# A change to a kernel

A Trainium2 kernel in Tile. Each change is traced through the code before it is run; then its result is given, and at the end why.

## The inputs

From the reference program:

~~~python
D_MODEL = 1024
BATCH = 1
SEQ = 1024
DEPTH = 1
CHUNK = 64
Q_BLOCK = 128
SB_HEAD_DIM = 64
SB_HEADS = D_MODEL // 128
SB_WIDTH = SB_HEADS * SB_HEAD_DIM
SSM_WIDTH = D_MODEL // 2
SSM_GROUP = 16
SSM_GROUPS = SSM_WIDTH // SSM_GROUP
SSM_STATE = 64
N_MEM = 256
XA_HEADS = 4
XA_HEAD_DIM = D_MODEL // XA_HEADS
D_FF = 11 * D_MODEL // 4
CONV_WIDTH = 3
RMS_EPS = 1e-6
IN_WIDTH = 3 * SB_WIDTH + SSM_WIDTH + 2 * D_MODEL
kernel_name = "hybrid_stickbreak_s5_memxattn_convffn"
_drawn_inputs = setup_inputs
def setup_inputs(seed: int = 0) -> dict:
    key = jax.random.key(seed)
    ks = jax.random.split(key, 32)
    L, D, G, P, C = DEPTH, D_MODEL, SSM_GROUPS, SSM_STATE, SSM_GROUP
    gain = lambda k: 1.0 + _normal(k, (L, D), 0.05)
    return {
        "x": _normal(ks[0], (BATCH, SEQ, D), 1.0),
        "mem": _normal(ks[1], (BATCH, N_MEM, D), 1.0),
        "norm_mix_pre": gain(ks[2]),
        "norm_mix_post": gain(ks[3]),
        "w_in": _normal(ks[4], (L, D, IN_WIDTH), D ** -0.5),
        "b_gate": _normal(ks[5], (L, 2 * D), 0.01),
        "ssm_a_re": -0.5 + _normal(ks[6], (L, G, P), 0.01),
        "ssm_a_im": jnp.pi * jnp.arange(P, dtype=jnp.float32)[None, None, :] + _normal(ks[7], (L, G, P), 0.01),
        "ssm_log_dt": jax.random.uniform(ks[8], (L, G), jnp.float32, math.log(1e-3), math.log(1e-1)),
        "ssm_b_re": _normal(ks[9], (L, G, P, C), (2 * C) ** -0.5),
        "ssm_b_im": _normal(ks[10], (L, G, P, C), (2 * C) ** -0.5),
        "ssm_c_re": _normal(ks[11], (L, G, C, P), (2 * P) ** -0.5),
        "ssm_c_im": _normal(ks[12], (L, G, C, P), (2 * P) ** -0.5),
        "ssm_d": _normal(ks[13], (L, SSM_WIDTH), 1.0),
        "ssm_w_glu": _normal(ks[14], (L, SSM_WIDTH, SSM_WIDTH), SSM_WIDTH ** -0.5),
        "ssm_b_glu": _normal(ks[15], (L, SSM_WIDTH), 0.01),
        "w_branch_attn": _normal(ks[16], (L, SB_WIDTH, D), SB_WIDTH ** -0.5),
        "w_branch_ssm": _normal(ks[17], (L, SSM_WIDTH, D), SSM_WIDTH ** -0.5),
        "w_out": _normal(ks[18], (L, D, D), D ** -0.5),
        "norm_xa_pre": gain(ks[19]),
        "norm_xa_post": gain(ks[20]),
        "norm_mem": gain(ks[21]),
        "xa_wq": _normal(ks[22], (L, D, D), D ** -0.5),
        "xa_wk": _normal(ks[23], (L, D, D), D ** -0.5),
        "xa_wv": _normal(ks[24], (L, D, D), D ** -0.5),
        "xa_wo": _normal(ks[25], (L, D, D), D ** -0.5),
        "norm_ffn_pre": gain(ks[26]),
        "norm_ffn_post": gain(ks[27]),
        "ffn_w_up": _normal(ks[28], (L, D, 2 * D_FF), D ** -0.5),
        "ffn_conv_w": _normal(ks[29], (L, CONV_WIDTH, 2 * D_FF), CONV_WIDTH ** -0.5),
        "ffn_conv_b": _normal(ks[30], (L, 2 * D_FF), 0.01),
        "ffn_w_down": _normal(ks[31], (L, D_FF, D), D_FF ** -0.5),
    }
def setup_inputs(seed=0):
    import zlib
    import numpy as np
    out = dict(_drawn_inputs(seed))
    spreads = {}
    factors = {'b_gate': 8.0,
     'ssm_a_re': 64.0,
     'ssm_b_re': 3.708,
     'ssm_b_im': 3.676,
     'ssm_c_re': 3.647,
     'ssm_c_im': 3.682,
     'ssm_b_glu': 33.472,
     'ffn_conv_b': 7.978}
    for name, (base, spread) in spreads.items():
        noise = np.random.default_rng([zlib.crc32(name.encode()), seed]).standard_normal(out[name].shape)
        drawn = base * np.exp(spread * noise) if base else spread * noise
        out[name] = __import__('jax').numpy.asarray(drawn.astype(out[name].dtype))
    for name, factor in factors.items():
        out[name] = (out[name] * factor).astype(out[name].dtype)
    return out
~~~

## The kernel

This version passes the check below. Parts that the changes do not touch are left out, as marked.

~~~python
# ... lines 1 to 3 stand in the diff
import concourse.tile as tile
from concourse import mybir
from concourse.masks import make_identity
from concourse._compat import with_exitstack
F32 = mybir.dt.float32
F32R = mybir.dt.float32r
BF16 = mybir.dt.bfloat16
AF = mybir.ActivationFunctionType
ALU = mybir.AluOpType
AX = mybir.AxisListType
PSUM = bass.MemoryType.PSUM
DRAM = bass.MemoryType.DRAM
P = 128
S = 1024
D = 1024
KT = D // P
NF = 22
EPS = 1e-6
NEG = -1e30
WS = 2
LEAD = 5
AHEAD = 8
EARLY_SSM = (10, 12, 14)
EARLY_ATT = ((15, 1), (3, 5), (7, 13), (2, 4, 6))
TWO_PI = 2.0 * math.pi
PI_CLAMP = 3.1415925
MAGIC = 12582912.0
CW1 = 6.28125
CW2 = 0.0019350051879882812
CW3 = TWO_PI - CW1 - CW2
def bc(ap, axis, shape):
    return ap.unsqueeze(axis).to_broadcast(shape)
@with_exitstack
def kernel_body(ctx: ExitStack, tc: tile.TileContext, a: dict, out: bass.AP, dbg=None):
    nc = tc.nc
    V, G, C, T = nc.vector, nc.gpsimd, nc.scalar, nc.tensor
    dma = nc.sync.dma_start
    const = ctx.enter_context(tc.tile_pool(name="const", bufs=1, side="left"))
    wpool = ctx.enter_context(tc.tile_pool(name="wpool", bufs=6, side="left"))
    dpool = ctx.enter_context(tc.tile_pool(name="dpool", bufs=1, space=DRAM))
    ha = ctx.enter_context(tc.tile_pool(name="ha", bufs=4, side="left"))
# ... lines 45 to 50 stand in the diff
    x1_d = dpool.tile([KT, P, D], F32, name="x1_d")
    x2_d = dpool.tile([KT, P, D], F32, name="x2_d")
    sd = [dpool.tile([7, P, 512], F32, name=f"sd{q}") for q in range(NF // 2)]
    td = [dpool.tile([4, P, 512], F32, name=f"td{q}") for q in range(NF // 2)]
    ident = const.tile([P, P], F32, name="ident")
    make_identity(nc, ident)
    identb = const.tile([P, P], BF16, name="identb")
    V.tensor_copy(identb, ident)
    maskb = const.tile([P, P], BF16, name="maskb")
    G.memset(maskb, 0.0)
    G.affine_select(
        out=maskb, in_=maskb, compare_op=ALU.is_gt, fill=NEG, base=0,
        pattern=[[-1, P]], channel_multiplier=1,
    )
    zcol = const.tile([P, 1], F32, name="zcol")
    G.memset(zcol, 0.0)
    mhalf = const.tile([P, 1], F32, name="mhalf")
    G.memset(mhalf, -0.5)
    bgate = const.tile([P, 16], F32, name="bgate")
    bglu = const.tile([P, 4], F32, name="bglu")
    psum = {}
    @contextmanager
    def banks(**tags):
        outer = dict(psum)
        with tc.tile_pool(name="ps_" + "_".join(tags), bufs=1, space=PSUM, reuse_waits="tile") as pool:
            psum.clear()
            psum.update({t: (pool, w, n) for t, (w, n) in tags.items()})
            yield
        psum.clear()
        psum.update(outer)
    def ps(tag):
        pool, w, n = psum[tag]
        return pool.tile([P, w], F32, tag=tag, name="ps_" + tag, bufs=n)
    def four(tag):
        if psum[tag][1] == 512:
            return [ps(tag) for _ in range(4)]
        t = [ps(tag), ps(tag)]
        return [t[0][:, :512], t[0][:, 512:], t[1][:, :512], t[1][:, 512:]]
    class Halves:
        def __init__(self, tag):
            self.tag, self.rest = tag, []
        def __call__(self):
            if not self.rest:
                t = ps(self.tag)
                self.rest = [t[:, 512:], t[:, :512]]
            return self.rest.pop()
    def f(ap):
        return ap.bitcast(F32)
    def wload(src, n=1024, lo=None):
        ws = wpool.tile([P, 1024], F32, tag="ws", name="ws", bufs=WS)
        wl = wpool.tile([P, 1024], F32R, tag="w", name="wl")
        wh = wpool.tile([P, 1024], F32R, tag="w", name="wh")
        dma(ws[:, :n], src)
        C.copy(wh[:, :n], ws[:, :n])
        if lo == "dma":
            C.mul(wl[:, :n], ws[:, :n], -1.0)
            G.dma_start(wl[:, :n], src, accum_op=ALU.add)
            return wh, wl
        (lo or V).tensor_tensor(wl[:, :n], ws[:, :n], f(wh[:, :n]), op=ALU.subtract)
        return wh, wl
    def mm3(acc, sh, sl, mh, ml, first, last):
        T.matmul(acc, sh, mh, start=first, stop=False)
        T.matmul(acc, sh, ml, start=False, stop=False)
        T.matmul(acc, sl, mh, start=False, stop=last)
    def split(dh, dl, src, lo=None):
        C.copy(dh, src)
        (lo or V).tensor_tensor(dl, src, f(dh), op=ALU.subtract)
    def projT_steps(acc, w, nk, hsl):
        wh, wl = w
        for k in range(nk):
            mh, ml = hsl(k)
            mm3(acc, wh[:, k * P:(k + 1) * P], wl[:, k * P:(k + 1) * P], mh, ml, k == 0, k == nk - 1)
            yield
    def projT(acc, w, nk, hsl):
        drain(projT_steps(acc, w, nk, hsl))
    def projN_steps(acc, chunks, stat, lo=None, order=None, have=None):
        have = {} if have is None else have
        order = order or range(len(chunks))
        for c in order:
            if c not in have:
                have[c] = wload(chunks[c], lo=lo)
            wh, wl = have[c]
            for k2 in range(2):
                k = 2 * c + k2
                for i in range(len(acc)):
                    sh, sl = stat(i, k)
                    mm3(acc[i], sh, sl, wh[:, k2 * 512:(k2 + 1) * 512], wl[:, k2 * 512:(k2 + 1) * 512],
                        c == order[0] and k2 == 0, c == order[-1] and k2 == 1)
                    yield
    def projN(acc, chunks, stat, lo=None):
        for _ in projN_steps(acc, chunks, stat, lo):
            pass
        return acc
    class Fill:
        def __init__(self, steps, count, slots):
            self.steps, self.rate, self.due = steps, count / slots, 0.0
        def __call__(self, slots=1):
            self.due += self.rate * slots
            while self.due >= 1.0:
                self.due -= 1.0
                next(self.steps, None)
    def pump(steps, n=1):
        for _ in range(n):
            next(steps, None)
    def drain(steps):
        for _ in steps:
            pass
# ... lines 158 to 165 left out
        G.tensor_tensor(o, r, mhalf, op=ALU.pow)
# ... lines 167 to 169 left out
        C.activation(xn, xt, AF.Square, accum_out=ss[:, 0:1])
        r = rstd_of(pool, ss)
        V.scalar_tensor_tensor(xn, xt, r, gain, op0=ALU.mult, op1=ALU.mult)
# ... lines 173 to 186 left out
    def h_hi(k, sl):
        return hT[0][k // 4][:, k % 4, sl]
    def h_lo(k, sl):
        return hT[1][k // 4][:, k % 4, sl]
    ra = ExitStack()
    ra.enter_context(banks(m=(512, 4), f=(512, 4)))
    pa = ra.enter_context(tc.tile_pool(name="pa", bufs=1, side="right"))
    r0 = ExitStack()
    p0 = r0.enter_context(tc.tile_pool(name="p0", bufs=1, side="right", reuse_waits="tile"))
# ... lines 196 to 204 left out
    def v_quad(qd, lo=None):
        acc = four("f")
# ... lines 207 to 213 left out
    drain(v_quad(0))
    def gate_early(gi, pool, tag, bufs, lo=G):
        w = wload(a["w_in_T"][8 + gi], lo=lo)
        for h in range(2):
            sl = slice(h * 512, (h + 1) * 512)
            acc = ps("f")
            yield from projT_steps(acc, w, KT, lambda k, sl=sl: (h_hi(k, sl), h_lo(k, sl)))
            gt = pool.tile([P, 512], F32, tag=tag, name="glog", bufs=bufs)
            C.activation(gt, acc, AF.Identity, bias=bgate[:, gi:gi + 1])
            dma(g_d[gi][:, sl], gt)
    U = [pa.tile([P, 8, 8, 16], F32, tag="uy", name=f"U{i}", bufs=4) for i in range(4)]
    def u_half(uh):
        acc = projN(four("mf"[uh]), [a["w_in_N"][1, c] for c in range(4)],
                    lambda i, k: (h_hi(k, slice(4 * uh + i, S, 8)), h_lo(k, slice(4 * uh + i, S, 8))))
# ... lines 228 to 233 left out
    pq = rp.enter_context(tc.tile_pool(name="pq", bufs=1, side="right", reuse_waits="tile"))
# ... lines 235 to 250 left out
    G.tensor_tensor(dt, ec, ldt, op=ALU.pow)
    V.tensor_tensor(xr, a_re, dt, op=ALU.mult)
    V.tensor_scalar(xr8, xr, 8.0, None, op0=ALU.mult)
    G.tensor_tensor(mag, ec, xr, op=ALU.pow)
    G.tensor_tensor(rho, ec, xr8, op=ALU.pow)
# ... lines 256 to 261 left out
    V.tensor_scalar(nq, nq, MAGIC, None, op0=ALU.add)
# ... lines 263 to 292 left out
    V.tensor_tensor(den, a_re, a_re, op=ALU.mult)
    V.tensor_tensor(t32, a_im, a_im, op=ALU.mult)
    V.tensor_tensor(den, den, t32, op=ALU.add)
    V.reciprocal(inv, den)
    V.tensor_tensor(cr, nr, a_re, op=ALU.mult)
    V.tensor_tensor(t32, ni, a_im, op=ALU.mult)
    V.tensor_tensor(cr, cr, t32, op=ALU.add)
    V.tensor_tensor(cr, cr, inv, op=ALU.mult)
    V.tensor_tensor(ci, ni, a_re, op=ALU.mult)
    V.tensor_tensor(t32, nr, a_im, op=ALU.mult)
    V.tensor_tensor(ci, ci, t32, op=ALU.subtract)
    V.tensor_tensor(ci, ci, inv, op=ALU.mult)
# ... lines 305 to 313 left out
    V.tensor_scalar(tx2, b2, sg, None, op0=ALU.mult)
    V.tensor_tensor(X, b1, crb, op=ALU.mult)
    V.tensor_tensor(tx, tx2, cib, op=ALU.mult)
    V.tensor_tensor(X, X, tx, op=ALU.add)
    V.tensor_tensor(Xs, tx2, crb, op=ALU.mult)
    V.tensor_tensor(tx, b1, cib, op=ALU.mult)
    V.tensor_tensor(Xs, Xs, tx, op=ALU.subtract)
# ... lines 321 to 374 left out
    def ssm_front(o, q, fill):
# ... lines 376 to 385 left out
        C.copy(E1, ev)
        C.copy(E2[:, :, 0, :], ev[:, :, 1, :])
# ... lines 388 to 394 left out
        V.tensor_tensor(F1, prb, y1b, op=ALU.mult)
        G.tensor_tensor(tq1, pib, y2b, op=ALU.mult)
        V.tensor_tensor(F1, F1, tq1, op=ALU.add)
        V.tensor_tensor(F2, prb, y2b, op=ALU.mult)
        G.tensor_tensor(tq2, pib, y1b, op=ALU.mult)
        G.tensor_tensor(F2, F2, tq2, op=ALU.subtract)
        fill(2)
        u_ps = ps("m")
        for j in range(4):
            T.transpose(u_ps[:, j * P:(j + 1) * P], U[o][:, 4 * q + j].rearrange("p m c -> p (m c)"), ident)
        Ug = pb.tile([P, 4, P], F32, tag="Ug", name="Ug", bufs=2)
        C.copy(Ug, u_ps.rearrange("p (g j) -> p g j", g=4))
        fill(2)
        b_ps, bs_ps = ps("m"), ps("m")
        for j in range(4):
            T.matmul(b_ps[:, j * P:(j + 1) * P], E1[:, j].rearrange("p h n -> p (h n)"), Ug[:, j],
                     start=True, stop=True)
            T.matmul(bs_ps[:, j * P:(j + 1) * P], E2[:, j].rearrange("p h n -> p (h n)"), Ug[:, j],
# ... lines 413 to 419 left out
        G.tensor_tensor(bp, bp, bt, op=ALU.add)
        r = pb.tile(s3, F32, tag="r", name="r")
        for j in range(4):
            V.tensor_tensor_scan(r[:, j], rho[:, g0 + 4 * q + j:g0 + 4 * q + j + 1].to_broadcast([P, P]),
                                 bp[:, j], 0.0, op0=ALU.mult, op1=ALU.add)
        rc = pb.tile(s3, F32, tag="rc", name="rc", bufs=2)
        rsn = pb.tile(s3, F32, tag="rsn", name="rsn", bufs=2)
        G.memset(rc[:, :, 0:1], 0.0)
        G.memset(rsn[:, :, 0:1], 0.0)
        V.tensor_tensor(rc[:, :, 1:P], r[:, :, 0:P - 1], cq[:, :, 0:P - 1], op=ALU.mult)
        G.tensor_tensor(rsn[:, :, 1:P], r[:, :, 0:P - 1], sq[:, :, 0:P - 1], op=ALU.mult)
        return Ug, rc, rsn, F1, F2
    def ssm_back(o, q, fill, Ug, rc, rsn, F1, F2):
        Tt, y8 = octets[o][3:]
        y_ps = ps("m")
        for j in range(4):
            yo = y_ps[:, j * P:(j + 1) * P]
            T.matmul(yo, Ug[:, j], Tt[:, :, 4 * q + j, :], start=True, stop=False)
            T.matmul(yo, rc[:, j], F1[:, j].rearrange("p m c -> p (m c)"), start=False, stop=False)
            T.matmul(yo, rsn[:, j], F2[:, j].rearrange("p m c -> p (m c)"), start=False, stop=True)
            fill()
        C.activation(y8[:, :, 4 * q:4 * q + 4, :].rearrange("p t g c -> p g t c"),
                     y_ps.rearrange("p (g t c) -> p g t c", g=4, t=8), AF.Gelu_apprx_tanh)
        if q == 0:
            return
        yT.append(pa.tile([P, S], F32, tag="uy", name=f"yT{o}", bufs=4))
        yv = yT[o].rearrange("p (j t) -> p t j", t=8)
        for h in range(2):
            yt_ps = ps("m")
            for t in range(4):
                T.transpose(yt_ps[:, t * P:(t + 1) * P], y8[:, 4 * h + t].rearrange("p g c -> p (g c)"), ident)
            C.copy(yv[:, 4 * h:4 * h + 4, :], yt_ps.rearrange("p (t j) -> p t j", t=4))
    def ssm_fill():
        yield from v_quad(1, lo=V)
        for gi in EARLY_SSM:
            yield from gate_early(gi, pa, "vt", 1, lo=V)
    steps = ssm_fill()
    fill = Fill(steps, 32 + 16 * len(EARLY_SSM), 66)
    pend = []
    for n in range(8):
        if n % 2 == 0:
            ssm_setup(n // 2)
        pend.append((n // 2, n % 2, fill, *ssm_front(n // 2, n % 2, fill)))
        if len(pend) == 2:
            ssm_back(*pend.pop(0))
    ssm_back(*pend.pop(0))
    drain(steps)
    rs.close()
    rg = ExitStack()
    pg = rg.enter_context(tc.tile_pool(name="pg", bufs=1, side="right", reuse_waits="tile"))
    yh = [pg.tile([P, S], F32R, name=f"yh{i}") for i in range(4)]
    yl = [pg.tile([P, S], F32R, name=f"yl{i}") for i in range(4)]
    for i in range(4):
        split(yh[i], yl[i], yT[i])
    for m in range(4):
        w = wload(a["w_glu_T"][m], 512)
        og = pg.tile([P, S], F32, tag="og", name="og", bufs=2)
        for h in range(2):
            sl = slice(h * 512, (h + 1) * 512)
            acc = ps("f")
            projT(acc, w, 4, lambda k: (yh[k][:, sl], yl[k][:, sl]))
            C.activation(og[:, sl], acc, AF.Sigmoid, bias=bglu[:, m:m + 1])
            G.tensor_tensor(og[:, sl], og[:, sl], yT[m][:, sl], op=ALU.mult)
        dma(os_d[m], og)
# ... lines 484 to 609 stand in the diff
    pm = rm.enter_context(tc.tile_pool(name="pm", bufs=1, side="right", reuse_waits="tile"))
    mg = [pm.tile([P, S], F32, name=f"mg{i}") for i in range(KT)]
    rc_ = ExitStack()
    pc = rc_.enter_context(tc.tile_pool(name="pc", bufs=2, side="right", reuse_waits="tile"))
    gates, branch = {}, {}
    early = EARLY_SSM + sum(EARLY_ATT, ())
    def gate(br, d):
        gi = (8 if br == 0 else 0) + d
        if gi in early:
            gates[br, d] = gt = pc.tile([P, S], F32, tag="gt", name="gt", bufs=3)
            dma(gt, g_d[gi])
            C.activation(gt, gt, AF.Sigmoid)
            return
        w = wload(a["w_in_T"][8 + gi])
        gates[br, d] = gt = pc.tile([P, S], F32, tag="gt", name="gt", bufs=3)
        for h in range(2):
            sl = slice(h * 512, (h + 1) * 512)
            acc = ps("f")
            projT(acc, w, KT, lambda k: (h_hi(k, sl), h_lo(k, sl)))
            C.activation(gt[:, sl], acc, AF.Sigmoid, bias=bgate[:, gi:gi + 1])
    def branch_in(br):
        oh, ol = [], []
# ... lines 632 to 637 stand in the diff
            oh.append(th)
            ol.append(tl)
        branch[br] = oh, ol
    def merge(br, d):
        oh, ol = branch[br]
        w = wload(a[("w_bs_T", "w_ba_T")[br]][d], 512)
        gt = gates[br, d]
        for h in range(2):
            sl = slice(h * 512, (h + 1) * 512)
            acc = ps("f")
            projT(acc, w, 4, lambda k: (oh[k][:, sl], ol[k][:, sl]))
            if br == 0:
                V.tensor_tensor(mg[d][:, sl], acc, gt[:, sl], op=ALU.mult)
            else:
                V.tensor_tensor(gt[:, sl], acc, gt[:, sl], op=ALU.mult)
                G.tensor_tensor(mg[d][:, sl], mg[d][:, sl], gt[:, sl], op=ALU.add)
    memT = pc.tile([P, 2, KT, 256], F32R, name="memT", bufs=1)
    def mem_norm():
        gme = gain_row(pc, "g_mem")
        for t in range(2):
            xt = pc.tile([P, D], F32, tag="o32", name="xm")
            dma(xt, a["mem"][t * P:(t + 1) * P, :])
            xn = pc.tile([P, D], F32, tag="o32", name="xmn")
            norm_T(pc, "t", xt, xn, gme,
                   lambda kk: (memT[:, 0, 4 * kk:4 * kk + 4, t * P:(t + 1) * P],
                               memT[:, 1, 4 * kk:4 * kk + 4, t * P:(t + 1) * P]))
    def mem_k(m):
        w = wload(a["xa_wk_T"][m])
        acc = ps("t")[:, :256]
        projT(acc, w, KT, lambda k: (memT[:, 0, k, :], memT[:, 1, k, :]))
        kt32 = pc.tile([P, 512], F32, tag="kv", name="kt32")
        C.copy(kt32[:, :256], acc)
        dma(mk_d[:, m, :], kt32[:, :256])
    def mem_v(dh):
        acc = [ps("t"), ps("t")]
        for _ in projN_steps(acc, [a["xa_wv_N"][dh, c] for c in range(4)],
                             lambda i, k: (memT[:, 0, k, i * P:(i + 1) * P], memT[:, 1, k, i * P:(i + 1) * P])):
            yield
        for i in range(2):
            v32 = pc.tile([P, 512], F32, tag="kv", name="mv32")
            C.copy(v32, acc[i])
            dma(mv_d[:, i, dh * 512:(dh + 1) * 512], v32)
    gate(0, 0)
    branch_in(0)
    mem_norm()
    gate(0, 1)
    for br in range(2):
        for d in range(KT):
            if d + 2 < KT:
                gate(br, d + 2)
            elif br == 0:
                gate(1, d + 2 - KT)
            merge(br, d)
            if br == 0:
                mem_k(d)
            else:
                if d % 4 == 0:
                    vs = mem_v(d // 4)
                pump(vs, 4 if d % 4 < 3 else 99)
        if br == 0:
            branch_in(1)
    rc_.close()
    hb = ctx.enter_context(tc.tile_pool(name="hb", bufs=4, side="left", reuse_waits="tile"))
    mT = []
    for h in range(2):
        mh = hb.tile([P, KT, 512], F32R, tag="hb", name=f"mh{h}")
        ml = hb.tile([P, KT, 512], F32R, tag="hb", name=f"ml{h}")
        for d in range(KT):
            split(mh[:, d], ml[:, d], mg[d][:, h * 512:(h + 1) * 512])
        mT.append((mh, ml))
    rm.close()
    rps = ExitStack()
    rps.enter_context(banks(m=(512, 6), t=(512, 2)))
    class OutProj:
        def __init__(self, pool, h, oT_, wname, xres, gpost, gpre, xout, put):
            self.__dict__.update(locals())
            self.xn = {}
            self.ys = [pool.tile([P, D], F32, tag="y", name="y", bufs=4) for _ in range(4)]
            self.ss = [pool.tile([P, 2], F32, tag="ss2", name="ss2", bufs=8) for _ in range(4)]
        def steps(self, dh, acc, tiles=range(4), lo=G, order=None, have=None):
            tiles = list(tiles)
            yield from projN_steps(acc, [a[self.wname][dh, c] for c in range(4)],
                                   lambda i, k: (self.oT_[0][:, k, tiles[i] * P:(tiles[i] + 1) * P],
                                                 self.oT_[1][:, k, tiles[i] * P:(tiles[i] + 1) * P]),
                                   lo=lo, order=order, have=have)
            for n, i in enumerate(tiles):
# ... lines 724 to 726 left out
        def mm(self, dh, acc, tiles=range(4), lo=G):
            drain(self.steps(dh, acc, tiles, lo))
# ... lines 729 to 750 left out
    p5 = r5.enter_context(tc.tile_pool(name="p5", bufs=1, side="right", reuse_waits="tile"))
# ... lines 752 to 754 left out
    def mix_out(h):
        def put(i, kk, tp):
            split(*(d[:, 4 * kk:4 * kk + 4, i * P:(i + 1) * P] for d in h2[h]), tp)
# ... lines 758 to 767 left out
        for dst, src in ((mk, mk_d), (mv, mv_d)):
# ... lines 769 to 778 left out
    for _ in range(7):
        pump(fin)
        pump(st, 3)
    drain(st)
    drain(fin)
    st = m1.steps(1, four("m"))
    for _ in range(4):
        pump(st, 6)
        pump(ml)
    drain(st)
# ... lines 789 to 799 left out
    for _ in range(6):
        pump(fin)
        pump(st, 4)
    drain(fin)
    drain(st)
    r5.close()
    rps.close()
    rps.enter_context(banks(m=(512, 4), a=(512, 3), t=(512, 1)))
    r6 = ExitStack()
    p6 = r6.enter_context(tc.tile_pool(name="p6", bufs=1, side="right", reuse_waits="tile"))
# ... lines 810 to 812 left out
    p6a = r6a.enter_context(tc.tile_pool(name="p6a", bufs=1, side="right", reuse_waits="tile"))
    have, yu, su, lows, again = {}, {}, {}, {}, [0]
    def wo_chunk(x):
# ... lines 816 to 823 left out
        ws = wpool.tile([P, 1024], F32, tag="ws", name="ws", bufs=WS)
        wl = wpool.tile([P, 1024], F32R, tag="w", name="wl")
        wh = wpool.tile([P, 1024], F32R, tag="w", name="wh")
# ... lines 827 to 830 left out
    def unit(u, tag, plan):
        yu[u] = [p6.tile([P, D], F32, tag="y", name="y", bufs=4) for _ in range(2)]
        su[u] = [p6.tile([P, 2], F32, tag="ss2", name="ss2", bufs=8) for _ in range(2)]
        seq = [(dh, c) for dh, *chunks in plan for c in chunks]
        for n, (dh, c) in enumerate(seq):
# ... lines 836 to 842 left out
            wh, wl = have[dh, c]
# ... lines 844 to 856 left out
        dh, acc = out_of[u]
        ysl = yu[u][i][:, dh * 512:(dh + 1) * 512]
        C.activation(ysl, acc[i], AF.Square, accum_out=su[u][i][:, dh:dh + 1])
# ... lines 860 to 867 left out
        V.scalar_tensor_tensor(y, y, r, xr, op0=ALU.mult, op1=ALU.add)
# ... lines 869 to 871 left out
        C.activation(xr, y, AF.Square, accum_out=ss[:, 0:1])
        yield
        r = rstd_of(p6, ss)
        V.scalar_tensor_tensor(xr, y, r, gfp, op0=ALU.mult, op1=ALU.mult)
# ... lines 876 to 888 left out
        V.reduce_max(mx, sc, axis=AX.X)
# ... lines 890 to 895 left out
        V.tensor_tensor(pt, pt, bc(sm, 2, s3), op=ALU.mult)
# ... lines 897 to 917 left out
    pend = []
    steps = iter(())
    for n, (h, hd, tp) in enumerate((h, hd, tp) for h in range(2) for hd in range(4) for tp in range(2)):
        if n % 4 == 0:
            drain(steps)
            steps = xa_q(*ahead[n]) if n in ahead else unit(0, "m", ((0, 0, 1, 2, 3), (1, 0, 1, 2, 3)))
            fill = Fill(steps, 32, 16)
# ... lines 925 to 929 left out
    drain(steps)
    r6a.close()
    rps.close()
    rps.enter_context(banks(p=(512, 6), t=(512, 2)))
    p6b = r6.enter_context(tc.tile_pool(name="p6b", bufs=1, side="right", reuse_waits="tile"))
# ... lines 935 to 949 left out
    def hi(name, u, src):
        C.copy(hl(name, u)[0], src)
    def low(name, u, src):
        h_, l_ = hl(name, u)
        V.tensor_tensor(l_, src, f(h_), op=ALU.subtract)
# ... lines 955 to 967 left out
        V.tensor_tensor(t3, r11, tp0, op=ALU.subtract)
        tp1 = flip(u, i, 1)
        V.tensor_tensor(r, tp1, r, op=ALU.add)
        V.tensor_tensor(t, r, r11, op=ALU.subtract)
# ... lines 972 to 977 left out
        V.tensor_tensor(s4, f(ah), t, op=ALU.subtract)
        low("S2", u, t)
        yield
        V.tensor_tensor(s4, s4, f(al), op=ALU.add)
# ... lines 982 to 993 left out
    by_hand.enter_context(tc.manual_schedule(engines={mybir.EngineType.PE}))
    def both(u):
        gs = [rows(u, 0), rows(u, 1)]
        for _ in range(4):
            for g in gs:
                pump(g)
    def paced(st, *work):
        for n, go in work:
            pump(st, n)
            go()
        drain(st)
    BACK, ON = (1, 1, 2, 3, 0), (0, 0, 1, 2, 3)
    paced(unit(1, "p", (BACK, ON)), (1, lambda: both(0)), (13, lambda: drain(turn(0, 0))), (4, lambda: drain(turn(0, 1))))
# ... lines 1007 to 1009 left out
    paced(unit(2, "p", (BACK, ON)), (1, lambda: both(1)), (13, lambda: drain(turn(1, 0))), (4, lambda: drain(turn(1, 1))))
    operand(ha, "ha", "S4")
    class Pair:
        def __init__(self, p):
            self.p, self.t = p, {}
            self.wv = None
        def load_g(self):
            self.wg = wpool.tile([P, 1024], F32, tag="ws", name="wg", bufs=WS)
# ... lines 1018 to 1024 left out
        def add(self, name, x, y):
# ... lines 1026 to 1047 left out
        def operand(self, prod):
# ... lines 1049 to 1059 left out
            if prod == 5:
                src = self.add("1", self.wv[:, lo_], self.wg[:, lo_])
            elif prod == 6:
                src = self.add("2", self.wv[:, hi_], self.t["1"])
            elif prod == 7:
                src = self.add("3", self.wv[:, hi_], self.wv[:, lo_])
            else:
                if self.p == 0:
                    t2 = f(ops[0, 6])
                    src = self.add("4", self.add("4a", self.wg[:, hi_], t2[:, 0]), t2[:, 1])
                else:
                    src = self.add("4", self.wg[:, hi_], self.t["2"])
# ... lines 1072 to 1089 left out
    def product(p, prod, cols=FULL):
# ... lines 1091 to 1094 left out
        acc = whole[:, cols]
        alone = prod in (1, 2, 5) or (p, prod) == (0, 4)
        for k in range(4):
            ks = slice(k * P, (k + 1) * P)
            T.matmul(acc, bm[:, 0, ks], q[:, 0, k, cols], start=alone and k == 0, stop=False,
                     skip_group_check=True)
# ... lines 1101 to 1106 left out
        src = acc.rearrange("p (c t) -> p c t", t=P)
# ... lines 1108 to 1122 left out
    drain(turn(2, 0))
    pump(st, 4)
    drain(turn(2, 1))
# ... lines 1126 to 1130 left out
    drain(pairs[0].first(1, 2))
    pump(st, 4)
    drain(pairs[0].first(5, 6))
# ... lines 1134 to 1136 left out
    drain(st)
    uu = ha.tile([P, 4, S], F32, tag="ha", name="uu")
    tail = ExitStack()
    tail.enter_context(tc.manual_schedule(engines={mybir.EngineType.Activation, mybir.EngineType.DVE}))
# ... lines 1141 to 1150 left out
    drain(last37)
# ... lines 1152 to 1154 left out
    drain(g0)
    product(0, 3, PART[0])
    drain(g1)
    product(0, 7, PART[0])
    drain(turn(3, 0))
# ... lines 1160 to 1170 left out
    drain(st)
# ... lines 1172 to 1174 left out
        V.tensor_tensor(block(0, right, b), block(0, right, b), block(1, right, b), op=ALU.add)
# ... lines 1176 to 1178 left out
    p7 = r7.enter_context(tc.tile_pool(name="p7", bufs=1, side="right", reuse_waits="tile"))
# ... lines 1180 to 1198 left out
        C.activation(c, place(p, right), AF.Identity, bias=cw[:, 3, n:n + 1], scale=cw[:, 2, n:n + 1])
# ... lines 1200 to 1207 left out
        V.tensor_tensor(g, g, conv.pop((p, 1)), op=ALU.mult)
    def keep(dst, x, y, op):
        t = p7.tile([P, 512], F32, tag="st", name="st", bufs=5)
        V.tensor_tensor(t, x, y, op=op)
        dma(dst, t)
        return t
    def down_left(q, part):
# ... lines 1215 to 1222 left out
        else:
            s2 = keep(sd[q][5], st_.pop(q), g0[:, h0], ALU.subtract)
# ... lines 1225 to 1274 left out
    def load2():
        prod, q = steps2[len(raws)]
        n = len(raws)
        raw = (p7.tile([P, 2, 512], F32, tag="wv", name="raw") if n == 2 else
               wpool.tile([P, 2, 512], F32, tag="ws" if n < 2 else "w", name="raw", bufs=WS if n < 2 else 6))
# ... lines 1280 to 1284 left out
    def ring_add():
        if len(ring) < 6:
            pool, tag = ((ha, "ha"), (hb, "hb"))[len(ring) in (2, 3, 5)]
            ring.append(pool.tile([P, 2, 2, 2, 512], F32R, tag=tag, name="dn"))
# ... lines 1289 to 1297 left out
        for _ in range(2):
            if len(raws) < min(len(steps2), i + AHEAD + 4, 10 if i < 4 else 999):
                load2()
        for _ in range(2):
# ... lines 1302 to 1321 left out
    rps.enter_context(banks(d=(512, 8)))
    bank_b = [ps("d") for _ in range(4)]
    bank_a = [ps("d") for _ in range(4)]
    for _ in range(6):
# ... lines 1326 to 1339 left out
        for sl in ((slice(0, D),) if t < KT - 1 else (h0, h1)):
# ... lines 1341 to 1353 left out
    i2, t0 = 0, None
    for prod in (2, 1, 5, 6, 3, 7):
        acc = bank_b if prod in (2, 5, 3) else bank_a
        for k in range(NF // 2):
# ... lines 1358 to 1368 left out
            elif i2 == 4:
# ... lines 1370 to 1372 left out
                p8 = r8.enter_context(tc.tile_pool(name="p8", bufs=1, side="right", reuse_waits="tile"))
# ... lines 1374 to 1390 left out
        if prod == 3:
            t0 = tail0()
    drain(t0)
# ... lines 1394 to 1421 left out
    for dst, src in (("g_mix_pre", "norm_mix_pre"), ("g_mix_post", "norm_mix_post"), ("g_xa_pre", "norm_xa_pre"),
                     ("g_xa_post", "norm_xa_post"), ("g_mem", "norm_mem"), ("g_ffn_pre", "norm_ffn_pre"),
                     ("g_ffn_post", "norm_ffn_post")):
        o[dst] = i[src]
    w = i["w_in"]
    o["w_in_T"] = _tile_T(cat([w[:, 0:1024], w[:, 2048:4096]], 1))
# ... lines 1428 to 1463 left out
~~~

## The check

Each version is built for the chip and then run in the instruction-level simulator with its race detector on. The run must end, and the outputs must be finite and agree with the reference within bounds. A version can fail by a data race, a semaphore race, a deadlock, NaN or inf, wrong values, a read of memory that it has not written, or a refusal by the build. The simulator fills memory that was never written with NaN and refuses most reads of bytes that still belong to an earlier tile. Tile gives a tile its slot at its first write; tiles of one tag take their slots in the order in which the code first writes them, while other ready work may be reordered; a deadlock over slots is found when the kernel is built.

## Change 1, to the kernel above

~~~diff
--- before.py
+++ after.py
@@ -1,3 +1,4 @@
+import heapq
 import math
 from contextlib import ExitStack, contextmanager
 import concourse.bass as bass
@@ -45,6 +46,7 @@
     v_d = dpool.tile([S, 512], F32, name="v_d")
     os_d = dpool.tile([4, P, S], F32, name="os_d")
     oa_d = dpool.tile([4, P, S], F32, name="oa_d")
+    ol_d = dpool.tile([4, P, S], F32, name="ol_d")
     g_d = dpool.tile([16, P, S], F32, name="g_d")
     mk_d = dpool.tile([P, KT, 256], F32, name="mk_d")
     mv_d = dpool.tile([P, 2, D], F32, name="mv_d")
@@ -484,126 +486,207 @@
     rg.close()
     ra.close()
     rb = ExitStack()
-    rb.enter_context(banks(z=(512, 3), w=(512, 2), o=(512, 1), f=(512, 2)))
+    rb.enter_context(banks(z=(512, 2), w=(512, 2), o=(512, 2), f=(512, 2)))
     pat = rb.enter_context(tc.tile_pool(name="pat", bufs=2, side="right", reuse_waits="tile"))
-    qk, vo, half = {}, {}, [None]
-    def qk_proj(pp):
-        Q = [pat.tile([P, S], F32R, tag=f"q{i}", name=f"q{i}") for i in range(2)]
-        K = [pat.tile([P, S], F32R, tag=f"k{i}", name=f"k{i}") for i in range(2)]
-        kl = [pat.tile([P, S], F32R, tag=f"kl{i}", name=f"kl{i}") for i in range(2)]
-        qk[pp] = Q, K, kl
-        for idx, hi, scale in ((4 + pp, K, 1.0), (pp, Q, 0.125)):
-            w = wload(a["w_in_T"][idx])
-            for h in range(2):
-                sl = slice(h * 512, (h + 1) * 512)
-                acc = ps("f")
-                yield from projT_steps(acc, w, KT, lambda k, sl=sl: (h_hi(k, sl), h_lo(k, sl)))
-                ql = None if hi is K else pat.tile([P, 512], F32R, tag="ql", name="ql", bufs=1)
+    rb.enter_context(tc.manual_schedule(engines={mybir.EngineType.PE, mybir.EngineType.Activation,
+                                                 mybir.EngineType.DVE, mybir.EngineType.Pool}))
+    LEAD_Z, LAG_W, STEP = 20.0, 5.0, 0.70
+    events = []
+    def at(t, go):
+        heapq.heappush(events, (t, len(seen), go))
+        seen.append(t)
+    seen = []
+    def all_events():
+        while events:
+            t, _, go = heapq.heappop(events)
+            go(t)
+    class Job:
+        def __init__(self, idx, start, out):
+            self.idx, self.start, self.out = idx, start, out
+        def load(self, t):
+            self.ws = wpool.tile([P, 1024], F32, tag="ws", name="ws", bufs=WS)
+            dma(self.ws, a["w_in_T"][self.idx])
+        def high(self, t):
+            self.wh = wpool.tile([P, 1024], F32R, tag="w", name="wh")
+            C.copy(self.wh, self.ws)
+        def low(self, t):
+            self.wl = wpool.tile([P, 1024], F32R, tag="w", name="wl")
+            V.tensor_tensor(self.wl, self.ws, f(self.wh), op=ALU.subtract)
+        def step(self, t, h, k):
+            sl = slice(h * 512, (h + 1) * 512)
+            if h == 0 and k == 0:
+                self.start()
+            if k == 0:
+                self.acc = ps("f")
+            mm3(self.acc, self.wh[:, k * P:(k + 1) * P], self.wl[:, k * P:(k + 1) * P], h_hi(k, sl), h_lo(k, sl),
+                k == 0, k == KT - 1)
+            if k == KT - 1:
+                self.out(t + STEP + 0.2, h, sl, self.acc)
+    qk, vo, half = {}, {}, {}
+    def qk_tiles(pp):
+        qk[pp] = [[pat.tile([P, S], F32R, tag=f"{n}{i}", name=f"{n}{i}") for i in range(2)] for n in ("q", "k", "kl")]
+    def qk_out(pp, key, scale):
+        def out(t, h, sl, acc):
+            Q, K, kl = qk[pp]
+            hi = K if key else Q
+            def parts(t):
+                ql = None if key else pat.tile([P, 512], F32R, tag="ql", name="ql", bufs=1)
                 for i in range(2):
                     ln, xl = slice(64 * i, 64 * i + 64), slice(64 - 64 * i, 128 - 64 * i)
-                    lo = kl[i][:, sl] if hi is K else ql
+                    lo = kl[i][:, sl] if key else ql
                     C.mul(hi[i][ln, sl], acc[ln], scale)
                     V.scalar_tensor_tensor(lo[ln], acc[ln], scale, f(hi[i][ln, sl]),
                                            op0=ALU.mult, op1=ALU.subtract)
-                    if hi is K:
+                    if key:
                         dma(f(hi[i][xl, sl]), f(hi[i][ln, sl]))
                         dma(f(lo[xl]), f(lo[ln]))
                     else:
                         dma(f(hi[i][xl, sl]), f(lo[ln]))
-    def att_values(pp):
-        v32 = pat.tile([P, KT, P], F32, tag="v32", name="v32", bufs=1)
-        dma(v32, v_d[:, pp * P:(pp + 1) * P].rearrange("(k p) c -> p k c", p=P))
-        vs = []
-        for hd in range(2):
-            vv = pat.tile([P, KT, P], F32R, tag="vv", name="vv")
-            m_, x_ = slice(64 * hd, 64 * hd + 64), slice(64 - 64 * hd, 128 - 64 * hd)
-            src = v32[:, :, 64 * hd:64 * hd + 64]
-            C.copy(vv[:, :, m_], src)
-            G.tensor_tensor(vv[:, :, x_], src, f(vv[:, :, m_]), op=ALU.subtract)
-            vs.append(vv)
-        vo[pp] = vs
-    def att_weights(pp, hd, c, fill):
+            at(t, parts)
+        return out
+    def gate_out(gi):
+        def out(t, h, sl, acc):
+            def put(t):
+                gt = pat.tile([P, 512], F32, tag="glog", name="glog", bufs=2)
+                C.activation(gt, acc, AF.Identity, bias=bgate[:, gi:gi + 1])
+                dma(g_d[gi][:, sl], gt)
+            at(t, put)
+        return out
+    def values(pp, hd):
+        m_, x_ = slice(64 * hd, 64 * hd + 64), slice(64 - 64 * hd, 128 - 64 * hd)
+        def load(t):
+            vo[pp, hd] = vv = pat.tile([P, KT, P], F32R, tag="vv", name="vv")
+            dma(f(vv[:, :, x_]), v_d[:, pp * P + 64 * hd:pp * P + 64 * hd + 64].rearrange("(k p) c -> p k c", p=P))
+        def high(t):
+            vv = vo[pp, hd]
+            C.copy(vv[:, :, m_], f(vv[:, :, x_]))
+        def low(t):
+            vv = vo[pp, hd]
+            V.tensor_tensor(vv[:, :, x_], f(vv[:, :, x_]), f(vv[:, :, m_]), op=ALU.subtract)
+        return load, high, low
+    rows_of = {}
+    def scores(t, n, c, j, n0, n1):
+        (pp, hd), qi = divmod(n, 2), 2 * c + j
         Q, K, kl = qk[pp]
-        ww = []
-        for qi in (2 * c, 2 * c + 1):
-            nk = (qi + 1) * P
-            qs = slice(qi * P, (qi + 1) * P)
-            s1 = pat.tile([P, S], F32, tag="s1", name="s1", bufs=4)
-            s2 = pat.tile([P, S], F32, tag="s2", name="s2", bufs=2)
-            for n0 in range(0, nk, 512):
-                n1 = min(nk, n0 + 512)
-                diag = n1 == nk
-                z = ps("z")[:, :n1 - n0]
-                T.matmul(z, Q[hd][:, qs], K[hd][:, n0:n1], start=True, stop=False, skip_group_check=True)
-                T.matmul(z, Q[hd][:, qs], kl[hd][:, n0:n1], start=False, stop=not diag, skip_group_check=True)
-                if diag:
-                    T.matmul(z[:, n1 - n0 - P:], identb, maskb, start=False, stop=True, skip_group_check=True)
-                C.activation(s2[:, n0:n1], z, AF.Sigmoid, scale=-1.0)
-                C.activation(s1[:, n0:n1], z, AF.Sigmoid)
-                fill()
-            V.tensor_tensor_scan(s2[:, :nk][:, ::-1], s2[:, :nk][:, ::-1], zcol.to_broadcast([P, nk]), 1.0,
-                                 op0=ALU.mult, op1=ALU.add)
-            G.tensor_tensor(s1[:, 0:nk - 1], s1[:, 0:nk - 1], s2[:, 1:nk], op=ALU.mult)
-            ww.append(s1)
-        return ww
-    def att_apply(pp, hd, c, ww, fill):
-        vv = vo[pp][hd]
-        lanes = slice(64 * hd, 64 * hd + 64)
-        xl = slice(64 - 64 * hd, 128 - 64 * hd)
-        o_ps = ps("o")
-        pend_w = []
-        def weigh(kp, wth, wtl):
-            for kt in (2 * kp, 2 * kp + 1):
-                q0 = P if kt == 2 * c + 1 else 0
-                for wt in (wth, wtl):
-                    T.matmul(o_ps[:, q0:256], vv[:, kt], wt[:, (kt % 2) * 256 + q0:(kt % 2) * 256 + 256],
-                             start=(kt == 0 and wt is wth), stop=(kt == 2 * c + 1 and wt is wtl),
-                             skip_group_check=True)
-        for kp in range(c + 1):
-            w_ps = ps("w")
-            for kt in (2 * kp, 2 * kp + 1):
-                for j in range(2):
-                    if kt <= 2 * c + j:
-                        T.transpose(w_ps[:, (kt % 2) * 256 + j * P:(kt % 2) * 256 + (j + 1) * P],
-                                    ww[j][:, kt * P:(kt + 1) * P], ident)
-            wth = pat.tile([P, 512], F32R, tag="wth", name="wth", bufs=3)
-            wtl = pat.tile([P, 512], F32R, tag="wtl", name="wtl", bufs=3)
-            for sl in ((slice(0, 512),) if kp < c else (slice(0, 256), slice(384, 512))):
-                split(wth[:, sl], wtl[:, sl], w_ps[:, sl])
-            fill()
-            if kp > 0:
-                weigh(kp - 1, *pend_w.pop(0))
-            pend_w.append((wth, wtl))
-        fill()
-        weigh(c, *pend_w.pop(0))
-        if c % 2 == 0:
-            half[0] = [pat.tile([P, 512], F32, tag=t, name=t, bufs=2) for t in ("oT", "ox")]
-        oT, ox = half[0]
-        cs_ = slice((c % 2) * 256, (c % 2 + 1) * 256)
-        C.copy(oT[lanes, cs_], o_ps[lanes, 0:256])
-        V.tensor_copy(ox[xl, cs_], o_ps[xl, 0:256])
-        if c % 2:
-            dma(ox[lanes, :], ox[xl, :])
-            G.tensor_tensor(oT[lanes, :], oT[lanes, :], ox[lanes, :], op=ALU.add)
-            dma(oa_d[pp][lanes, (c // 2) * 512:(c // 2 + 1) * 512], oT[lanes, :])
-    def att_fill(pp):
-        if pp < 3:
-            yield from qk_proj(pp + 1)
-        for gi in EARLY_ATT[pp]:
-            yield from gate_early(gi, pat, "glog", 2)
-    steps = qk_proj(0)
-    pend = []
+        nk = (qi + 1) * P
+        diag = n1 == nk
+        qs = slice(qi * P, (qi + 1) * P)
+        z = ps("z")[:, :n1 - n0]
+        T.matmul(z, Q[hd][:, qs], K[hd][:, n0:n1], start=True, stop=False, skip_group_check=True)
+        T.matmul(z, Q[hd][:, qs], kl[hd][:, n0:n1], start=False, stop=not diag, skip_group_check=True)
+        if diag:
+            T.matmul(z[:, n1 - n0 - P:], identb, maskb, start=False, stop=True, skip_group_check=True)
+        w = (n1 - n0) / 512.0
+        def sig(t):
+            if diag:
+                rows_of[n, c, j] = (pat.tile([P, (2 * c + 2) * P], F32, tag=f"s1{c}", name="s1", bufs=2),
+                                    pat.tile([P, S], F32, tag="s2", name="s2", bufs=3))
+            s1, s2 = rows_of[n, c, j]
+            C.activation(s2[:, n0:n1], z, AF.Sigmoid, scale=-1.0)
+            C.activation(s1[:, n0:n1], z, AF.Sigmoid)
+        def scan(t):
+            s2 = rows_of[n, c, j][1]
+            V.tensor_tensor_scan(s2[:, n0:n1][:, ::-1], s2[:, n0:n1][:, ::-1], zcol.to_broadcast([P, n1 - n0]),
+                                 1.0 if diag else s2[:, n1:n1 + 1], op0=ALU.mult, op1=ALU.add)
+        def rest(t):
+            s1, s2 = rows_of[n, c, j]
+            e = n1 - 1 if diag else n1
+            G.tensor_tensor(s1[:, n0:e], s1[:, n0:e], s2[:, n0 + 1:e + 1], op=ALU.mult)
+        t += 0.5 * w + 0.4
+        at(t, sig)
+        at(t + 0.7 * w + 0.2, scan)
+        at(t + 2.2 * w + 0.5, rest)
+    weights_of = {}
+    def transposes(t, n, c, kp):
+        w_ps = ps("w")
+        for kt in (2 * kp, 2 * kp + 1):
+            for j in range(2):
+                if kt <= 2 * c + j:
+                    T.transpose(w_ps[:, (kt % 2) * 256 + j * P:(kt % 2) * 256 + (j + 1) * P],
+                                rows_of[n, c, j][0][:, kt * P:(kt + 1) * P], ident)
+        sls = (slice(0, 512),) if kp < c else (slice(0, 256), slice(384, 512))
+        def high(t):
+            weights_of[n, c, kp] = wth, wtl = [pat.tile([P, 512], F32R, tag=x, name=x, bufs=3) for x in ("wth", "wtl")]
+            for sl in sls:
+                C.copy(wth[:, sl], w_ps[:, sl])
+        def low(t):
+            wth, wtl = weights_of[n, c, kp]
+            for sl in sls:
+                V.tensor_tensor(wtl[:, sl], w_ps[:, sl], f(wth[:, sl]), op=ALU.subtract)
+        at(t + 0.7, high)
+        at(t + 1.4, low)
+    def weigh(t, n, c, kp):
+        pp, hd = divmod(n, 2)
+        if kp == 0:
+            half[n, c] = ps("o")
+        o_ps, vv = half[n, c], vo[pp, hd]
+        for kt in (2 * kp, 2 * kp + 1):
+            q0 = P if kt == 2 * c + 1 else 0
+            for wt in weights_of[n, c, kp]:
+                T.matmul(o_ps[:, q0:256], vv[:, kt], wt[:, (kt % 2) * 256 + q0:(kt % 2) * 256 + 256],
+                         start=(kt == 0 and wt is weights_of[n, c, kp][0]),
+                         stop=(kt == 2 * c + 1 and wt is weights_of[n, c, kp][1]), skip_group_check=True)
+        if kp < c:
+            return
+        def put(t):
+            if c % 2 == 0:
+                half[n] = pat.tile([P, 512], F32, tag="oT", name="oT", bufs=2)
+            oT = half[n]
+            C.copy(oT[:, (c % 2) * 256:(c % 2 + 1) * 256], o_ps[:, :256])
+            if c % 2:
+                lanes, xl = slice(64 * hd, 64 * hd + 64), slice(64 - 64 * hd, 128 - 64 * hd)
+                cols = slice((c // 2) * 512, (c // 2 + 1) * 512)
+                dma(oa_d[pp][lanes, cols], oT[lanes])
+                dma(ol_d[pp][lanes, cols], oT[xl])
+        at(t + 0.9, put)
+    groups = []
+    nz = nt = 0
+    for n in range(8):
+        for c in range(4):
+            for j in range(2):
+                nk = (2 * c + j + 1) * P
+                for n0 in ((512, 0) if nk > 512 else (0,)):
+                    n1 = min(nk, n0 + 512)
+                    groups.append((nz * 8 / 3 - LEAD_Z, scores, (n, c, j, n0, n1), 0.5 * (n1 - n0) / 512 + 0.1))
+                    nz += 1
+            for kp in range(c + 1):
+                groups.append((nt * 3.2, transposes, (n, c, kp), 0.45))
+                groups.append((nt * 3.2 + LAG_W, weigh, (n, c, kp), 0.5))
+                nt += 1
+    groups.sort(key=lambda g: g[0])
+    jobs, fills = [], []
     for pp in range(4):
-        drain(steps)
-        steps = att_fill(pp)
-        fill = Fill(steps, 32 * (pp < 3) + 16 * len(EARLY_ATT[pp]), 52)
-        att_values(pp)
-        for n in range(8):
-            pend.append((pp, n // 4, n % 4, att_weights(pp, n // 4, n % 4, fill)))
-            if len(pend) == 2:
-                att_apply(*pend.pop(0), fill)
-    att_apply(*pend.pop(0), fill)
-    drain(steps)
+        jobs.append([Job(4 + pp, lambda pp=pp: qk_tiles(pp), qk_out(pp, True, 1.0)),
+                     Job(pp, lambda: None, qk_out(pp, False, 0.125))])
+        jobs += [[Job(8 + gi, lambda: None, gate_out(gi))] for gi in EARLY_ATT[pp - 1]] if pp else []
+    jobs += [[Job(8 + gi, lambda: None, gate_out(gi))] for gi in EARLY_ATT[3]]
+    for k, js in enumerate(jobs):
+        seq = [(j, h) for h in range(2) for j in js] if k == 0 else [(j, h) for j in js for h in range(2)]
+        fills += [(j, h, k) for j, h in seq for k in range(KT)]
+    t, nf, begun = 0.0, 0, {}
+    def fill(upto):
+        nonlocal t, nf
+        while nf < min(upto, len(fills)):
+            job, h, k = fills[nf]
+            begun.setdefault(job, t)
+            at(t, lambda t, job=job, h=h, k=k: job.step(t, h, k))
+            t += STEP
+            nf += 1
+    for g, (_, go, args, took) in enumerate(groups):
+        fill((22, 25, 28, 31)[g] if g < 4 else 38 + round((len(fills) - 38) * (g - 4) / (len(groups) - 4)))
+        at(t, lambda t, go=go, args=args: go(t, *args))
+        if go is weigh and args[1] == 0:
+            begun.setdefault(args[0], t)
+        t += took
+    fill(len(fills))
+    for job, t0 in begun.items():
+        if isinstance(job, Job):
+            for dt_, go in ((-14.0, job.load), (-5.0, job.high), (-3.8, job.low)):
+                at(t0 + dt_, go)
+        else:
+            for dt_, go in zip((-12.0, -5.0, -3.8), values(*divmod(job, 2))):
+                at(t0 + dt_, go)
+    all_events()
     rb.close()
     rm = ExitStack()
     rm.enter_context(banks(f=(512, 6), t=(512, 2)))
@@ -632,6 +715,10 @@
         for i in range(4):
             o32 = pc.tile([P, S], F32, tag="o32", name="o32")
             dma(o32, (os_d, oa_d)[br][i])
+            if br:
+                ox = pc.tile([P, S], F32, tag="o32", name="ox")
+                dma(ox, ol_d[i])
+                V.tensor_tensor(o32, o32, ox, op=ALU.add)
             th = pc.tile([P, S], F32R, tag=f"oh{i}", name="oh", bufs=1)
             tl = pc.tile([P, S], F32R, tag=f"ol{i}", name="ol", bufs=1)
             split(th, tl, o32)
~~~

### Trace

1. Hunks in order.
 - `import heapq`.
 - `ol_d`: a new DRAM tile `[4, P, S]`.
 - Banks become `z=2, w=2, o=2, f=2`. PE, Activation, DVE and Pool enter a manual schedule inside `rb`.
 - The attention phase becomes a heap of timed events. `Job` uses tags `ws`, `w` and `f`. `qk_out` and `gate_out` use `q*/k*/kl*/ql/glog`. `values` uses `vv` without `v32`. `scores` uses `z`, `s1{c}` and `s2`. `transposes` uses `w`, `wth` and `wtl`. `weigh` uses `o` and `oT`, with `ox` gone.
 - `branch_in(1)` loads `ol_d[i]` into a second `o32` tile and adds it.

2. Space. PSUM holds 2+2+2+2 = 8 banks of 512 fp32, which is exact. In SBUF, the old `s1` 16 + `s2` 8 + `v32` 4 + `vv` 8 + `oT`/`ox` 8 makes 44 KiB. The new `s1{c}` 2·(1+2+3+4)=20 + `s2` 12 + `vv` 8 + `oT` 4 also makes 44 KiB. Closed.

3. What decides deadlock here? Four engines run in emission order, so every dependency should point backwards in heap order. That holds for data if each producer pops before its consumer. It holds for slots if, at a tile's first write, all accesses of the tile `bufs` earlier have popped. The heap key `(t, len(seen), go)` has a unique second field, so functions are never compared.

4. Rates. There are 19 jobs (8 q/k, 11 gates) of 16 steps, so 304 fills. Per head there are 12 scores and 10 each of transposes and weighs, so 256 groups in all. From group 4 on, the rate is 266/252 = 1.056, so `round` gives at least one fill (0.70) before each group. Both key streams advance 32 per head (12·8/3 and 10·3.2).

5. Projections at the start. The order is K0h0 (fills 0–7), Q0h0 (8–15), K0h1 (16–23), Q0h1 (24–31). Q0h0's last step is at 10.5 and its `parts` at 11.4. The first scores come at 22·0.7 = 15.4. Group 4 (qi=4, columns 512–640) needs the h1 halves. Fill 31 follows group 3, then fills 32–37, so group 4 is 4.9 after fill 31 and `parts` 0.9 after it. Closed.

6. `ws` and `w`. `load` is at −14, `high` −5, `low` −3.8. K0 begins at 0, Q0 at 5.6, K1 near 24. K1's load near 10 follows K0's `low` at −3.8, and later jobs are about 17 or more apart, so two `ws` slots suffice. `w` holds three jobs. Q1 (fill 48) is the fourth, and its `high` comes long after K0's last fill 23. Job 4 starts at fill 64, after Q0's fill 31. Closed.

7. `f`: output is 0.9 after the eighth step, and the tile two later starts more than 6 after. `ql` with one slot is written and copied out inside one event. `glog` likewise.

8. q/k generations. qk[2] is first written at about fill 104, group 66. The last score using qk[0] is nz=23, key 41.3, group about 49. qk[1] is complete at fill 64, group 29, and first needed at group 49. For qk[3]: first write at group 127, qk[1]'s last read at about 112; complete at 150, needed at 179. Closed.

9. `z`. `sig` pops at 0.5w+0.4, at most 0.9 after the matmul. Two groups later is at least 1.4 plus the groups' own time. Closed by `fill` giving a step per group.

10. Split scan. Blocks go `(512, 0)`. The upper block seeds with 1.0, and the lower with `s2[:, n1:n1+1]`, column 512, which the reversed scan wrote last. The old state was a running product, so the carry is the same value. Could the lower `sig` or `scan` pop first? The upper scan is at T+1.2w+0.6, at most T+1.8. The lower scan is at T'+1.8 with T' > T, and `sig` likewise by 0.9. The Trainium skill warns that a DVE `[P,1]` operand just written is stale without a semaphore; Tile tracks this read and emits the wait. The operand is SBUF fp32, starts at partition 0 and lies outside the output columns. The Vector page speaks of `tensor_tensor_scan` with a pointer scalar, so the form exists. Legal.

11. `rest`. For nk=640 the upper block multiplies columns 512–638 by `s2` 513–639; the lower multiplies 0–511 by 1–512, including the carry column. The old product covered 0..nk−2, so the union matches. Both operands are in SBUF, which suits Pool.

12. Transposes after `rest`? `rest` is at most T+3.6. The last score of (n,c) precedes its first transposes by 17.3, 15.2, 10.9 and 9.9 keys for c=0..3. The least is seven groups, over 8 time units. Closed.

13. `s1{c}` has two slots, both rows of one (n,c). The next head's first score is at keys 12, 17.3, 22.7, 33.3, and the last transposes of this head are at 0, 6.4, 16, 28.8. The gap is at least 4.5 keys, all positive. `s2` has three slots. Row r+3's `sig` trails row r's last score by at least three scores in steady state, over 9 units against 3.6. At the opening, row 3 trails row 0 by 7.35 against 1.6, and row 5 trails row 2 by more than seven fills. Row 7 at z10 trails row 4's z5 by nine groups. Closed.

14. `w`, `wth`, `wtl`. `low` is 1.4 after the transposes; the next-but-one `w` is 6.4 keys on. `weigh` N lies at +5 keys and transposes N+3 at +9.6, so three slots suffice. The tightest place is the end: groups 253, 254, 255 are transposes 79, weigh 78, weigh 79, with fill targets 301, 302, 303. Weigh 79 is 0.45+0.7+0.5+0.7 = 2.35 after transposes 79, past `low` at 1.4. Closed. The unwritten quarter of the diagonal tile is skipped by `slice(384, 512)` and by `q0 = P`.

15. `o` and `oT`. Output is 0.9 after the last weigh, and the bank two tiles later opens at least two weighs on. `start` is true only at kt=0 with the first entry of the stored list, and each group owns its bank. `oT` is finished and sent before the second-next allocation.

16. `vv`. The load writes all `x_` columns, `high` fills `m_`, `low` replaces `x_` with x−high, at −12, −5, −3.8 before the first weigh. The load for head n comes about 11 weighs (35 keys) minus 12 units after head n−2's last weigh. The layout matches the old one. Closed.

17. Output. Partitions `lanes` carry the high product and `xl` the low. Both are stored, to `oa_d[pp][lanes]` and `ol_d[pp][lanes]`, for both heads and both column halves, so all 128×1024 of each are written. `branch_in(1)` adds them on V, so the old sum returns. `o32` has two slots: `o32` and `ox` both live, and neither waits on a later tile.

18. Weighing. Names resolve: `nonlocal t, nf` binds kernel-level variables, and the inner `out` stays local to its factory, leaving the kernel's parameter alone. No backward dependency was found. The riskiest new access is the carry `s2[:, n1:n1+1]`, closed by the block order `(512, 0)` and the `rows_of` pairing. What remains is builder behaviour under a manual schedule of four engines. The forecast is a pass.

Verdict before the run: it passes the check (chance of passing: 83 in 100).

### Result

The version passed the check. It also gave the right result on a Trainium2 chip.

## Why change 1 passed

A near version read memory that it had not written, or went out of bounds:

~~~text
RuntimeError: Attempt to read data for sbuf tensor q0_2273 (id: 330) accessed memory that's uninitialized
~~~

From that version to this one:

~~~diff
--- before.py
+++ after.py
@@ -673,11 +673,10 @@
             t += STEP
             nf += 1
-    fill(16)
     for g, (_, go, args, took) in enumerate(groups):
+        fill((22, 25, 28, 31)[g] if g < 4 else 38 + round((len(fills) - 38) * (g - 4) / (len(groups) - 4)))
         at(t, lambda t, go=go, args=args: go(t, *args))
         if go is weigh and args[1] == 0:
             begun.setdefault(args[0], t)
         t += took
-        fill(16 + 4 * (g + 1) if g < 4 else 32 + round((len(fills) - 32) * (g - 3) / (len(groups) - 4)))
     fill(len(fills))
     for job, t0 in begun.items():
~~~

It holds because every producer pops from the event heap before its reader. The place that the near version broke is the first score, which reads `Q[hd][:, qs]`; the margin there is now 4.0, while step 14's last weigh has only 0.95. `Q0`'s first half ends at fill 15, time 10.5. `self.out(t + STEP + 0.2, h, sl, self.acc)` puts `parts`, which writes that half, at 11.4.

The line `fill((22, 25, 28, 31)[g] if g < 4 else ...)` stands before each group's `at`, so group 0 is at 22·0.70 = 15.4, after the write. The near version called `fill(16)` and queued group 0 at 11.2, before 11.4. Its matmul was emitted ahead of any writer of `q0`. `K0`'s half was already out at 5.8, so `Q` is the operand left unwritten; the message names `q0_2273`. That group 0 raised it is likely, since the message names no instruction.

The near version had the same gap at group 4. Its `fill(32)` left 0.70 after fill 31, against the 0.9 that `parts` needs. Here fills 31 to 37 come before group 4, so it stands 4.9 later. The rule comes from the code (heap order is emission order) and from the message.

The trace in hindsight. The forecast was right. Step 5 decided it, and its numbers recount.

Step 4 is false: "19 jobs (8 q/k, 11 gates)" and "304 fills". `EARLY_ATT` holds nine gates, so there are 17 jobs and 272 fills. "266/252 = 1.056" is 234/252, about 0.93, and "at least one fill" is false: 18 groups get none. Step 9's "a step per group" falls with it, though `z` still closes, because of any two neighbouring groups at least one gets a fill: 0.70 and the groups' own time exceed the wait for `sig`.

Step 8's "group 66", "29", "127", "150" and needed "at group 49" become about 75, 32, 144, 170 and 51. Its order survives: 170 precedes 179. Step 14's "301, 302, 303" are 269, 270, 271; its 2.35 stands.

The pass settles the doubt about four engines under a manual schedule.

To carry over. Where a hand-timed event list fixes emission order, compare the first consumer's time with the time at which its producer's output event pops, including the delay added after the last step, and count the jobs from the printed lists.
